# A change to a kernel

A Trainium2 kernel in Tile. Each change is traced through the code before it is run; then its result is given, and at the end why.

## The inputs

From the reference program:

~~~python
D_MODEL = 2048
BATCH = 1
SEQ = 256
DEPTH = 1
N_META = 16
Q_BLOCK = 128
HEAD_DIM = 128
FOX_HEADS = 6
FOX_W = FOX_HEADS * HEAD_DIM
DIFF_HEADS = 4
DIFF_QK = 64
DIFF_V = 128
DIFF_W = DIFF_HEADS * DIFF_V
CONV_CH = 768
CONV_WIDTH = 31
MIX_W = FOX_W + DIFF_W + CONV_CH
D_FF = 5632
FFN_CONV = 3
EPS = 1e-6
SUBLN_EPS = 1e-5
FOX_SCALE = HEAD_DIM ** -0.5
DIFF_SCALE = DIFF_QK ** -0.5
O_FQ = 0
O_FK = O_FQ + FOX_W
O_FV = O_FK + FOX_W
O_FF = O_FV + FOX_W
O_DQ = O_FF + FOX_HEADS
O_DK = O_DQ + DIFF_HEADS * 2 * DIFF_QK
O_DV = O_DK + DIFF_HEADS * 2 * DIFF_QK
O_CG = O_DV + DIFF_W
N_IN = O_CG + 2 * CONV_CH
CHUNK = 64
ROPE_THETA = 500000.0
NEG_INF = -1e30
N_BRANCHES = 2
MLA_HEADS = 8
MLA_NOPE = 128
MLA_ROPE = 64
MLA_V = 128
MLA_Q_RANK = 512
MLA_KV_RANK = 256
DSA_HEADS = 8
DSA_KV_HEADS = 2
DSA_GROUP = DSA_HEADS // DSA_KV_HEADS
DSA_HEAD_DIM = 128
DSA_ROT = DSA_HEAD_DIM // 4
IDX_HEADS = 16
IDX_DIM = 64
IDX_ROT = IDX_DIM // 4
DSA_TOPK_MAX = 256
PEER_HEADS = 8
def setup_inputs(seed=0):
    out = dict(first_inputs(seed))
    for name, value in second_inputs(seed + 1).items():
        if name != "x":
            out[name + "_2"] = value
    return out
def setup_inputs(seed=0):
    import zlib
    import numpy as np
    out = dict(_drawn_inputs(seed))
    spreads = {}
    factors = {'ln_b': 3.564,
     'norm_mix_g_2': 5.789,
     'mla_q_norm_g_2': 8.0,
     'mla_kv_norm_g_2': 8.0,
     'norm_ffn_g_2': 26.897,
     'norm_final_g_2': 31.453}
    for name, (base, spread) in spreads.items():
        noise = np.random.default_rng([zlib.crc32(name.encode()), seed]).standard_normal(out[name].shape)
        drawn = base * np.exp(spread * noise) if base else spread * noise
        out[name] = __import__('jax').numpy.asarray(drawn.astype(out[name].dtype))
    for name, factor in factors.items():
        out[name] = (out[name] * factor).astype(out[name].dtype)
    return out
~~~

## The kernel

This version passes the check below. Parts that the changes do not touch are left out, as marked.

~~~python
from collections import deque
import numpy as np
import concourse.bass as bass
import concourse.tile as tile
from concourse import mybir
F32 = mybir.dt.float32
F32R = mybir.dt.float32r
BF16 = mybir.dt.bfloat16
I32 = mybir.dt.int32
U32 = mybir.dt.uint32
AF = mybir.ActivationFunctionType
OP = mybir.AluOpType
AX = mybir.AxisListType
P = 128
D = 2048
NKT = D // P
T0 = 272
TS = 14
T1 = T0 - TS
T = 256
NEG = -1e30
MARK = -3e38
EPS = 1e-6
SUBLN_EPS = 1e-5
FOX_H, DIFF_H, CONV_T, TAPS = 6, 4, 6, 31
FF_T = 44
MLA_H, DSA_H, IDX_H = 8, 8, 16
PEER_H, TOPK = 8, 16
NE_T = 128
# ... lines 30 to 32 left out
DSA_SCALE = P ** -0.5
# ... lines 34 to 64 left out
S_GU = _order(range(2 * FF_T), range(NKT), 4)
S_DN = _order(range(NKT), range(FF_T), 1)
S_IN2A = _order(range(N2A), range(NKT), 4)
# ... lines 68 to 82 left out
S_PQ = _order(range(PEER_H), range(NKT), 4)
# ... lines 84 to 95 left out
GV = {}
def _gv(name, n):
# ... lines 98 to 107 stand in the diff
    RAHEAD = RAW_BUFS - 1
    SAHEAD = 3
    def __init__(self, nc, raw_pool, split_pool, plan):
# ... lines 111 to 117 stand in the diff
        self.nd += 1
    def _split(self):
        c, half = divmod(self.ns, 2)
        src = self.raw[c][:, 4 * half:4 * half + 4, :]
        hi = self.sp.tile([P, 4, P], F32R, name="whi")
        lo = self.sp.tile([P, 4, P], F32R, name="wlo")
        self.nc.scalar.copy(hi, src)
        self.nc.vector.tensor_tensor(out=lo, in0=src, in1=hi.bitcast(F32), op=OP.subtract)
        self.parts[self.ns] = (hi, lo)
        if half:
            del self.raw[c]
        self.ns += 1
    def next(self):
# ... lines 131 to 137 stand in the diff
class Lanes:
    def __init__(self):
        self.seq, self.par, self.rate, self.credit = {}, [], {}, {}
    def add(self, lane, gen, rate=1.0):
        self.seq.setdefault(lane, deque()).append(gen)
        self.rate.setdefault(lane, rate)
        self.credit.setdefault(lane, 0.0)
# ... lines 145 to 175 left out
    for _ in g:
        pass
def _body(tc, A, out, tap=None, stop=None):
    nc = tc.nc
    V, S, G, PE = nc.vector, nc.scalar, nc.gpsimd, nc.tensor
    PSUM = bass.MemoryType.PSUM
    pools = []
    def open_pool(name, bufs=1, **kw):
        cm = tc.tile_pool(name=name, bufs=bufs, reuse_waits="tile", **kw)
        p = cm.__enter__()
        pools.append((p, cm))
        return p
    def close_pool(p):
        i = next(i for i, (q, _) in enumerate(pools) if q is p)
        pools.pop(i)[1].__exit__(None, None, None)
    base = open_pool("base")
# ... lines 192 to 209 stand in the diff
    accp = open_pool("acc", bufs=4, space=PSUM)
# ... lines 211 to 216 stand in the diff
    cm, cg = chunks("w_mla"), chunks("w_in2b")
    plan += chunks("w_uv") + cm[:4] + cg[:2 * G_FIRST] + cm[4:] + cg[2 * G_FIRST:] + chunks("w_br") + chunks("w_out2") + chunks("w_pq")
    plan += chunks("w_u")
    plan += [A["peer_v"][e * P:(e + 1) * P, c * 1024:(c + 1) * 1024] for e in range(NE_T) for c in range(2)]
    st = Stream(nc, rawp, splitp, plan)
    lanes = Lanes()
# ... lines 223 to 226 left out
        PE.matmul(ps, wh, xh, start=first, stop=False)
        PE.matmul(ps, wh, xl, start=False, stop=False)
        PE.matmul(ps, wl, xh, start=False, stop=last)
    def mmc(ps, wh, wl, xhl, first, last):
        if not last:
            PE.matmul(ps[:, 0:512], wh, xhl, start=first, stop=False)
            PE.matmul(ps[:, 0:T], wl, xhl[:, 0, :], start=False, stop=False)
        else:
            PE.matmul(ps[:, 0:T], wl, xhl[:, 0, :], start=False, stop=False)
            PE.matmul(ps[:, 0:512], wh, xhl, start=False, stop=True)
    def gemm(slots, mm, done, pre=None, after=None):
        left = {}
        for m, _ in slots:
            left[m] = left.get(m, 0) + 1
        total = dict(left)
        live = {}
        for s0 in range(0, len(slots), 4):
            if pre is not None:
                pre(s0 // 4)
            hi, lo = st.next()
            for j, (m, k) in enumerate(slots[s0:s0 + 4]):
                if m not in live:
                    live[m] = accp.tile([P, 512], F32, name="acc")
                first, last = left[m] == total[m], left[m] == 1
                left[m] -= 1
                mm(m, live[m], hi[:, j, :], lo[:, j, :], k, first, last)
                if last:
                    done(m, live.pop(m))
            lanes.pump()
    def evac_sum(pool, ps, dst, scale=1.0):
# ... lines 257 to 280 stand in the diff
    def split(src, hi, lo):
        S.copy(hi, src)
# ... lines 283 to 299 stand in the diff
    cs = stA.tile([70, T0], BF16, name="cs")
    lamv = stA.tile([P, 4, 64], F32, name="lamv")
    neglam = stA.tile([P, 1], F32, name="neglam")
# ... lines 303 to 316 stand in the diff
        t = wk.tile([P, 2, 64], F32, name="lamt", bufs=1)
        V.tensor_tensor(out=t[:, 0, :], in0=lamv[:, 0, :], in1=lamv[:, 1, :], op=OP.mult)
        V.tensor_tensor(out=t[:, 1, :], in0=lamv[:, 2, :], in1=lamv[:, 3, :], op=OP.mult)
# ... lines 320 to 322 left out
        V.tensor_tensor(out=small[:, 4:5], in0=small[:, 3:4], in1=small[:, 2:3], op=OP.subtract)
        V.tensor_scalar(neglam, small[:, 4:5], -LAM_INIT, None, OP.add)
        V.tensor_scalar(gsub, gcol("gsub", 0), 1.0 - LAM_INIT, None, OP.mult)
        yield
    U = {}
    cacc = {}
# ... lines 329 to 356 stand in the diff
        for i in range(2, CONV_T):
            G.tensor_tensor(out=s, in0=s, in1=cacc[i], op=OP.add)
            yield
        ps = accp.tile([P, 512], F32, name="acc")
        PE.matmul(ps[:, 0:T1], ones, s, start=True, stop=True)
# ... lines 362 to 376 stand in the diff
            yield
        for i in range(CONV_T):
            S.activation(cacc[i], cacc[i], AF.Silu, scale=gcol("lng", i), bias=gcol("lnb", i))
        yield
        for i in range(CONV_T):
# ... lines 382 to 385 left out
    def scores1(q, k, i, ps, off, fox_h=None):
# ... lines 387 to 412 left out
        for i, (k0, n) in enumerate(KT1):
# ... lines 414 to 424 left out
        for j, (k0, n) in enumerate(KT1):
# ... lines 426 to 431 left out
        ps = wk.tile([P, 510], F32, name="ptS", bufs=1)
# ... lines 433 to 442 left out
    def fox_head(h, q, k, v):
# ... lines 444 to 446 left out
        p = wk.tile([P, 564], F32, name="P1")
# ... lines 448 to 452 left out
        for i in range(3):
            nq = QT[i][1]
# ... lines 455 to 460 stand in the diff
        yield
        o = pv1(vt, ps)
        yield
        split(o[:, 0:T1], Y[:, 0, h, :], Y[:, 1, h, :])
        ready.add(h)
    def diff_head(h, q, ka, kb, v):
# ... lines 467 to 469 left out
        p1 = wk.tile([P, 564], F32, name="P1")
        p2 = wk.tile([P, 564], F32, name="P1")
# ... lines 472 to 485 left out
        for i in range(3):
            nq = QT[i][1]
            V.reciprocal(st2[0:nq, 6 + i:7 + i], st2[0:nq, 3 + i:4 + i])
# ... lines 489 to 494 stand in the diff
        yield
# ... lines 496 to 508 stand in the diff
        ready.add(6 + h)
    def forget(ps):
        z = wk.tile([FOX_H, T0], F32, name="fz", bufs=1)
        V.tensor_tensor(out=z, in0=ps[0:FOX_H, 0:T0], in1=rstd1[0:FOX_H, :], op=OP.mult)
        V.tensor_scalar(z, z, gcol("bf", 0)[0:FOX_H, :], None, OP.add)
# ... lines 514 to 516 left out
        S.activation(a, a, AF.Exp, scale=-1.0)
        S.activation(a, a, AF.Ln, bias=1.0)
        yield
        V.tensor_scalar(z, z, 0.0, None, OP.min)
        V.tensor_tensor(out=z, in0=z, in1=a, op=OP.subtract)
        V.memset(a, 0.0)
        yield
        c = wk.tile([FOX_H, T0], F32, name="fc", bufs=1)
        V.tensor_tensor_scan(c, z, a, 0.0, OP.add, OP.add)
        yield
        for j in range(3):
            V.tensor_copy(cs[32 * j:32 * j + FOX_H, :], c)
# ... lines 529 to 540 stand in the diff
            t = wk.tile([P, T0], F32, name="gsb")
            V.tensor_tensor(out=t, in0=ps[:, 0:T0], in1=rstd1, op=OP.mult)
            U[i] = u = wk.tile([P, 30 + T0], F32, name="u", bufs=6)
            cacc[i] = wk.tile([P, T1], F32, name="cacc", bufs=6)
            def rest(t=t, u=u, i=i):
                S.activation(t, t, AF.Sigmoid)
                G.memset(u[:, 0:30], 0.0)
                yield
# ... lines 549 to 557 stand in the diff
        elif kind == "ff":
            lanes.post(forget(ps))
        elif kind in ("fq", "dq"):
            t = wk.tile([P, T0], F32, name="q1", bufs=3)
            V.scalar_tensor_tensor(out=t, in0=ps[:, 0:T0], scalar=FOX_SCALE if kind == "fq" else DIFF_SCALE, in1=rstd1,
# ... lines 563 to 565 left out
            t = wk.tile([P, T0], F32, name="k1", bufs=3)
# ... lines 567 to 569 left out
            ta = wk.tile([P, T0], F32, name="k1", bufs=3)
# ... lines 571 to 576 left out
        else:
            t = wk.tile([P, T0], F32, name="v1", bufs=3)
            V.tensor_tensor(out=t, in0=ps[:, 0:T0], in1=rstd1, op=OP.mult)
            if kind == "fv":
                lanes.add("attn", fox_head(i, hold["q"], hold["k"], t))
# ... lines 582 to 610 stand in the diff
    if tap:
        tap("m1", m1)
    if stop == "m1":
# ... lines 614 to 645 stand in the diff
        else:
            mmc(ps, wh, wl, hn2[:, k, :, T1 - T:T1], f, l)
    def gate_done(i, ps):
        w = F["w"]
        g = w.tile([P, T1], F32, name="g", bufs=3)
# ... lines 651 to 660 stand in the diff
        F["s", i] = c
        yield
    def up_done(i, ps):
        w = F["w"]
# ... lines 665 to 669 left out
        V.tensor_tensor(out=u, in0=u, in1=F.pop(("s", i)), op=OP.mult)
        yield
        split(u, F["a"][:, i, 0, :], F["a"][:, i, 1, :])
        F["r", i] = True
    def post_now(gen):
# ... lines 675 to 682 stand in the diff
    def mm_dn(m, ps, wh, wl, k, f, l):
        while ("r", k) not in F:
            lanes.pump_post()
# ... lines 686 to 695 stand in the diff
    if stop == "m2":
        return finish()
    close_pool(wkn)
    close_pool(F["act"])
# ... lines 700 to 730 stand in the diff
    C2 = float(np.float32(2 * np.pi - C1))
    C3 = float(2 * np.pi - C1 - C2)
    MAGIC = 12582912.0
    PI_IN = float(np.nextafter(np.float32(np.pi), np.float32(0)))
    def tables():
# ... lines 736 to 741 stand in the diff
        V.memset(epst[:, 1:2], float(np.pi / 2))
        yield
        for j, kind in enumerate(("mla", "dsa", "idx")):
            r = wb.tile([P, T], F32, name="angr", tag="isc")
            n = wb.tile([P, T], F32, name="angn", tag="isc")
            V.tensor_scalar(r, posf, gcol("freq", j), None, OP.mult)
            V.tensor_scalar(n, r, INV2PI, MAGIC, OP.mult, OP.add)
            V.tensor_scalar(n, n, MAGIC, None, OP.subtract)
            yield
            for c in (C1, C2, C3):
                V.scalar_tensor_tensor(out=r, in0=n, scalar=-c, in1=r, op0=OP.mult, op1=OP.add)
            V.tensor_scalar(r, r, PI_IN, -PI_IN, OP.min, OP.max)
            yield
            sn = stB.tile([P, T], F32, name="sin" + kind)
            co = stB.tile([P, T], F32, name="cos" + kind)
            S.activation(sn, r, AF.Sin, scale=gcol("sign", j))
            S.activation(r, r, AF.Abs)
            S.activation(co, r, AF.Sin, scale=-1.0, bias=epst[:, 1:2])
            tabs[kind] = (sn, co)
            yield
# ... lines 762 to 770 left out
        G.tensor_tensor(out=q[r0:r1, :], in0=q[r0:r1, :], in1=co[r0:r1, :], op=OP.mult)
        G.tensor_tensor(out=q[r0:r1, :], in0=q[r0:r1, :], in1=t[r0:r1, :], op=OP.add)
        yield
    B = {}
    def evac_norm(ps, dst, scale=1.0):
        t = wb.tile([P, T], F32, name="evt")
        S.copy(t, ps[:, T:2 * T])
        V.tensor_tensor(out=t, in0=ps[:, 0:T], in1=t, op=OP.add)
        V.scalar_tensor_tensor(out=dst, in0=t, scalar=scale, in1=rstdx, op0=OP.mult, op1=OP.mult)
# ... lines 780 to 782 left out
    ssq = {}
    def lat_done(i, ps):
        yield from evac_norm(ps, cq[:, i, :])
        grp = "q" if i < 4 else "kv"
        if grp not in ssq:
            ssq[grp] = SumSq(nrm, T, grp)
        ssq[grp].add(cq[:, i, :])
# ... lines 790 to 796 stand in the diff
                V.scalar_tensor_tensor(out=cq[:, j, :], in0=cq[:, j, :], scalar=g, in1=r, op0=OP.mult, op1=OP.mult)
                split(cq[:, j, :], chl[:, j, 0, :], chl[:, j, 1, :])
                yield
            B["lat", grp] = True
    def padded_pair(src, name, r0):
        a = stB.tile([P, T], F32, name=name + "A")
        b = stB.tile([P, T], F32, name=name + "B")
# ... lines 804 to 807 left out
        B[name] = (a, b)
# ... lines 809 to 836 left out
    def rot_done(kind, i, ps):
        name, table, rows, scale = {"dk": ("dk", "dsa", 64, 1.0), "dq": ("dq", "dsa", 64, DSA_SCALE),
# ... lines 839 to 842 left out
        B[kind, i] = t
        yield
    gd = [tc.dram_tile([P, 2, T], F32, name=f"gd{m}") for m in range(NKT)]
    def gate2_done(g, m, ps):
        if g == 0:
            B["g", m] = wb.tile([P, 2, T], F32, name="gt2", bufs=3)
# ... lines 849 to 852 left out
        V.tensor_tensor(out=gt, in0=ps[:, 0:T], in1=t, op=OP.add)
        yield
        G.tensor_tensor(out=gt, in0=gt, in1=rstdx, op=OP.mult)
        yield
        S.activation(gt, gt, AF.Tanh, scale=0.5)
        yield
# ... lines 859 to 864 stand in the diff
        elif kind == "ckv":
# ... lines 866 to 883 left out
    def index_scores(tt):
        n = P * (tt + 1)
        yield from need("ik", *[("iq", j) for j in range(8)])
        acc = wb.tile([P, T], F32, name="isc", bufs=2)[:, 0:n]
# ... lines 888 to 908 left out
        V.tensor_tensor(out=acc, in0=acc, in1=maskB[:, o:o + n], op=OP.add)
# ... lines 910 to 918 left out
    def head2(kind, h):
# ... lines 920 to 932 left out
        ps = atp.tile([P, 512], F32, name="s", bufs=2)
# ... lines 934 to 944 left out
        st_ = wb.tile([P, 6], F32, name="st2")
# ... lines 946 to 948 left out
        V.reciprocal(st_[:, 4:6], st_[:, 2:4])
# ... lines 950 to 955 stand in the diff
        yield
        pt = wb.tile([P, 384], F32, name="pt2", bufs=2)
        S.copy(pt, tp[:, 0:384])
        yield
        o = atp.tile([P, 512], F32, name="o")
        PE.matmul(o[:, 0:T], v[0], pt[:, 0:T], start=True, stop=False)
        PE.matmul(o[:, P:T], v[1], pt[:, T:384], start=False, stop=True)
# ... lines 963 to 970 stand in the diff
        for k in range(2):
            for n in range(2):
                while ("lat", "kv") not in B:
                    lanes.pump_post()
                hi, lo = st.next()
                hi, lo = hi.rearrange("p a b -> p (a b)"), lo.rearrange("p a b -> p (a b)")
# ... lines 977 to 990 left out
    def mla_pair(p):
# ... lines 992 to 995 left out
        def done(m, ps):
# ... lines 997 to 1003 left out
            elif kind == "kn":
# ... lines 1005 to 1007 left out
                lanes.add("attn", head2("mla", h))
            else:
                evac_sum(wb, ps, t, MLA_SCALE)
                B["mlar", p] = t
                lanes.post(rope(t, "mla", 0, 128))
# ... lines 1013 to 1018 stand in the diff
    mm_g = lambda m, ps, wh, wl, k, f, l: mmc(ps, wh, wl, xhl[:, k, :, :], f, l)
    gemm(S_IN2B[:nb], mm_g, done_in2)
    while ("out", 3) not in B:
        lanes.pump()
# ... lines 1023 to 1029 left out
        slot = (8 if m[0] == "b" else 0) + k
# ... lines 1031 to 1039 left out
        V.scalar_tensor_tensor(out=t, in0=g[:, 0, :], scalar=1.0, in1=t, op0=OP.add, op1=OP.mult)
        V.scalar_tensor_tensor(out=b, in0=g[:, 1, :], scalar=1.0, in1=b, op0=OP.add, op1=OP.mult)
        V.tensor_tensor(out=t, in0=t, in1=b, op=OP.add)
        yield
        S.activation(mhl[:, m, 0, :], t, AF.Copy, scale=0.5)
        V.scalar_tensor_tensor(out=mhl[:, m, 1, :], in0=t, scalar=0.5, in1=mhl[:, m, 0, :].bitcast(F32),
                               op0=OP.mult, op1=OP.subtract)
# ... lines 1047 to 1050 left out
    def done_br(m, ps):
        nonlocal mhl
        if mhl is None:
            lanes.drain_post()
# ... lines 1055 to 1065 left out
    if stop == "br":
        lanes.drain_post()
        return finish()
    x3d = [tc.dram_tile([P, T], F32, name=f"x3d{k}") for k in range(NKT)]
    x3hl = None
    ss3 = SumSq(nrm, T, "x3")
    def mm_out2(m, ps, wh, wl, k, f, l):
        while ("mg", k) not in B:
            lanes.pump_post()
        mmc(ps, wh, wl, mhl[:, k, :, :], f, l)
    def x3_done(m, ps):
# ... lines 1077 to 1084 stand in the diff
        G.tensor_tensor(out=res, in0=res, in1=t, op=OP.add)
        yield
# ... lines 1087 to 1093 stand in the diff
    lanes.drain_post()
    if stop == "x3":
        return finish()
    lanes.drain()
    close_pool(wb)
# ... lines 1099 to 1101 left out
    rstd3 = pe.tile([P, T], F32, name="rstd3", bufs=1)
    iota = pe.tile([P, P], F32, name="iota", bufs=1)
    TI = pe.tile([P, 2, T], F32, name="TI", bufs=1)
    ghi = pe.tile([P, T], F32R, name="ghi", bufs=1)
    glo = pe.tile([P, T], F32, name="glo", bufs=1)
# ... lines 1107 to 1114 left out
    K = {}
# ... lines 1116 to 1124 left out
        ps = atp.tile([P, 512], F32, name="s", bufs=2)
# ... lines 1126 to 1141 left out
    def peer_slots():
# ... lines 1143 to 1188 left out
        close_pool(tk)
        K["gp"] = open_pool("gp")
        K["G"] = K["gp"].tile([P, NE_T, T], F32, name="G")
    def gate_matrix():
# ... lines 1193 to 1219 stand in the diff
        V.tensor_tensor(out=t, in0=ps[:, 0:T], in1=t, op=OP.add)
        V.tensor_tensor(out=q, in0=t, in1=rstd3, op=OP.mult)
        lanes.add("peer", peer_head(h, q))
# ... lines 1223 to 1235 stand in the diff
        S.copy(t, ps[:, T:2 * T])
        V.tensor_tensor(out=z, in0=ps[:, 0:T], in1=t, op=OP.add)
        yield
        G.tensor_tensor(out=z, in0=z, in1=rstd3, op=OP.mult)
# ... lines 1240 to 1244 left out
    lanes.drain_post()
    lanes.drain()
    Gm = K["G"]
# ... lines 1248 to 1252 left out
    acc = [[vps.tile([P, 512], F32, name=f"y{tt}{n}") for n in range(4)] for tt in range(2)]
# ... lines 1254 to 1260 left out
        V.tensor_tensor(out=c, in0=c, in1=Gm[:, e, :], op=OP.mult)
# ... lines 1262 to 1267 left out
    def vmm(e, n, tt, hi, lo):
        c = C[e]
        ps = acc[tt][n]
        ch, cl = (c[:, j, tt * P:(tt + 1) * P] for j in range(2))
        hi, lo = hi.rearrange("p a b -> p (a b)"), lo.rearrange("p a b -> p (a b)")
        PE.matmul(ps, ch, hi, start=e == 0, stop=False)
        PE.matmul(ps, cl, hi, start=False, stop=False)
        PE.matmul(ps, ch, lo, start=False, stop=e == NE_T - 1)
    for e in range(NE_T):
# ... lines 1277 to 1286 left out
        if e < NE_T - 1:
            for n in range(4):
                hi, lo = st.next()
# ... lines 1290 to 1293 left out
        else:
            parts = [st.next() for _ in range(4)]
# ... lines 1296 to 1302 left out
    for tt in range(2):
        for n in range(4):
            sq = pe.tile([P, 512], F32, name="fsq", tag="evt")
# ... lines 1306 to 1314 left out
def _const_arrays():
    c = {"ident": np.eye(P, dtype=np.float32)}
    m = np.zeros((P, 564), np.float32)
    for i, (q0, nq) in enumerate(QT):
        nk = KT1[i][0] + KT1[i][1]
# ... lines 1320 to 1330 stand in the diff
        n = P * (tt + 1)
        m[:, P * tt:P * tt + n] = np.where(np.arange(n)[None, :] // 64 <= (tt * P + np.arange(P))[:, None] // 64, 0.0, NEG)
    c["maskB"] = m
    c["iota"] = np.ascontiguousarray(np.broadcast_to(np.arange(P, dtype=np.float32)[None], (P, P)))
    return c
def _chunked(w, slots, index=None):
# ... lines 1337 to 1345 left out
    return out.reshape(n, P, 1024)
def _cols(v):
    return np.ascontiguousarray(v.reshape(-1, P).T)
def _arrays(inputs):
# ... lines 1350 to 1357 stand in the diff
    put("pre_mix", _cols(I["g_pre_mix"][0]))
    put("post_mix", _cols(I["g_post_mix"][0]))
    put("pre_ffn", _cols(I["g_pre_ffn"][0]))
    put("post_ffn", _cols(I["g_post_ffn"][0]))
    put("mix2", _cols(I["norm_mix_g_2"][0]))
# ... lines 1363 to 1403 left out
    o2 = dict(zip(["cq", "ckv", "kr", "dq", "dk", "dv", "iq", "ik", "iw", "g"],
# ... lines 1405 to 1452 left out
def kernel(**inputs):
# ... lines 1454 to 1457 left out
    A = {k: nc.dram_tensor(k, v.shape, mybir.dt.from_np(v.dtype), kind="ExternalInput").ap() for k, v in arrays.items()}
# ... lines 1459 to 1464 left out
~~~

## The check

Each version is built for the chip and then run in the instruction-level simulator with its race detector on. The run must end, and the outputs must be finite and agree with the reference within bounds. A version can fail by a data race, a semaphore race, a deadlock, NaN or inf, wrong values, a read of memory that it has not written, or a refusal by the build. The simulator fills memory that was never written with NaN and refuses most reads of bytes that still belong to an earlier tile. Tile gives a tile its slot at its first write; tiles of one tag take their slots in the order in which the code first writes them, while other ready work may be reordered; a deadlock over slots is found when the kernel is built.

## Change 1, to the kernel above

~~~diff
--- before.py
+++ after.py
@@ -98,10 +98,13 @@
     GV[name] = (GV.get("_n", 0), n)
     GV["_n"] = GV.get("_n", 0) + n
 for _n, _c in [("pre_mix", 16), ("post_mix", 16), ("pre_ffn", 16), ("post_ffn", 16), ("mix2", 16), ("ffn2", 16),
-               ("dw", TAPS * CONV_T), ("bdw", CONV_T), ("lng", CONV_T), ("lnb", CONV_T), ("fconv", 3 * FF_T),
-               ("gsub", 1), ("mq", 4), ("mkv", 2), ("bf", 1), ("freq", 3), ("sign", 3)]:
+               ("mq", 4), ("mkv", 2), ("freq", 3), ("sign", 3)]:
     _gv(_n, _c)
 NGV = GV["_n"]
+for _n, _c in [("dw", TAPS * CONV_T), ("bdw", CONV_T), ("lng", CONV_T), ("lnb", CONV_T), ("fconv", 3 * FF_T),
+               ("gsub", 1), ("bf", 1)]:
+    _gv(_n, _c)
+NGV_ALL = GV["_n"]
 RAW_BUFS = 3
 G_FIRST = 10
 class Stream:
@@ -111,7 +114,7 @@
         self.nc, self.rp, self.sp, self.plan = nc, raw_pool, split_pool, plan
         self.i = self.nd = self.ns = 0
         self.raw, self.parts = {}, {}
-    def _load(self):
+    def load(self):
         t = self.rp.tile([P, 8, P], F32, name="raw")
         self.nc.sync.dma_start(t.rearrange("p a b -> p (a b)"), self.plan[self.nd])
         self.raw[self.nd] = t
@@ -131,7 +134,7 @@
         i = self.i
         self.i += 1
         while self.nd < len(self.plan) and self.nd <= i // 2 + self.RAHEAD:
-            self._load()
+            self.load()
         while self.ns < 2 * len(self.plan) and self.ns <= i + self.SAHEAD:
             self._split()
         return self.parts.pop(i)
@@ -192,18 +195,16 @@
     ident = base.tile([P, P], F32, name="ident")
     ones = base.tile([P, P], F32, name="ones")
     gv = base.tile([P, NGV], F32, name="gv")
-    epst = base.tile([P, 2], F32, name="epst")
+    epst = base.tile([P, 4], F32, name="epst")
     identb = base.tile([P, P], BF16, name="identb")
-    S.dma_start(gv, A["gv"])
-    S.dma_start(ident, A["ident"])
+    S.dma_start(gv, A["gv"][:, 0:NGV])
     V.memset(ones, 1.0)
     V.memset(epst[:, 0:1], EPS)
     V.memset(epst[:, 1:2], SUBLN_EPS)
-    V.tensor_copy(identb, ident)
     def gcol(name, i):
         o, n = GV[name]
         assert i < n
-        return gv[:, o + i:o + i + 1]
+        return gv[:, o + i:o + i + 1] if o < NGV else gv1[:, o - NGV + i:o - NGV + i + 1]
     rawp = open_pool("raw", bufs=RAW_BUFS)
     splitp = open_pool("split", bufs=4)
     bigx = open_pool("bigx")
@@ -211,6 +212,8 @@
     atp = open_pool("att", bufs=1, space=PSUM)
     ring = open_pool("ring", bufs=4, side="right")
     nrm = open_pool("nrm", bufs=2, side="right")
+    g1p = open_pool("g1p", bufs=1, side="right")
+    gv1 = g1p.tile([P, NGV_ALL - NGV], F32, name="gv1")
     def chunks(name):
         return [A[name][i] for i in range(A[name].shape[0])]
     plan = chunks("w_in1") + chunks("w_out1") + chunks("w_gu") + chunks("w_dn") + chunks("w_in2a")
@@ -257,24 +260,61 @@
         t = pool.tile([P, T], F32, name="evt")
         S.activation(t, ps[:, T:2 * T], AF.Copy, scale=scale)
         V.scalar_tensor_tensor(out=dst, in0=ps[:, 0:T], scalar=scale, in1=t, op0=OP.mult, op1=OP.add)
+    def warm_sqrt():
+        S.activation(epst[:, 2:3], epst[:, 0:1], AF.Sqrt)
     class SumSq:
-        def __init__(self, pool, n, name):
+        def __init__(self, pool, n, name, acc=None):
             self.pool, self.n = pool, n
-            self.acc = pool.tile([P, n], F32, name="ssacc" + name, tag="ssacc")
+            self.acc = acc if acc is not None else pool.tile([P, n], F32, name="ssacc" + name, tag="ssacc")
             self.first = True
-        def add(self, src):
+            self.sq = deque()
+        def square(self, src):
             if self.first:
                 S.activation(self.acc, src, AF.Square)
                 self.first = False
                 return
-            sq = self.pool.tile([P, self.n], F32, name="sq")
-            S.activation(sq, src, AF.Square)
-            G.tensor_tensor(out=self.acc, in0=self.acc, in1=sq, op=OP.add)
+            self.sq.append(self.pool.tile([P, self.n], F32, name="sq", bufs=4))
+            S.activation(self.sq[-1], src, AF.Square)
+        def accumulate(self):
+            if self.sq:
+                G.tensor_tensor(out=self.acc, in0=self.acc, in1=self.sq.popleft(), op=OP.add)
+        def add(self, src):
+            self.square(src)
+            self.accumulate()
+        def total(self, ps):
+            parts = [self.acc] + list(self.sq)
+            self.sq.clear()
+            for i, t in enumerate(parts):
+                PE.matmul(ps[:, 0:self.n], ones, t, start=i == 0, stop=i == len(parts) - 1)
+        def newton(self, dst, ps, count, eps):
+            self.total(ps)
+            v = self.pool.tile([P, self.n], F32, name="std", bufs=1)
+            t = self.pool.tile([P, self.n], F32, name="sq", bufs=4)
+            V.tensor_scalar(v, ps[:, 0:self.n], 1.0 / count, eps, OP.mult, OP.add)
+            V.tensor_scalar(dst.bitcast(I32), v.bitcast(I32), -0.5, float(0x5F3759DF), OP.mult, OP.add)
+            for _ in range(3):
+                V.tensor_tensor(out=t, in0=dst, in1=dst, op=OP.mult)
+                V.scalar_tensor_tensor(out=t, in0=t, scalar=-0.5, in1=v, op0=OP.mult, op1=OP.mult)
+                V.scalar_tensor_tensor(out=dst, in0=t, scalar=1.5, in1=dst, op0=OP.add, op1=OP.mult)
         def rstd(self, dst, ps, count, eps_i=0):
-            PE.matmul(ps[:, 0:self.n], ones, self.acc, start=True, stop=True)
-            std = self.pool.tile([P, self.n], F32, name="std")
+            self.total(ps)
+            std = self.pool.tile([P, self.n], F32, name="std", bufs=1)
             S.activation(std, ps[:, 0:self.n], AF.Sqrt, bias=epst[:, eps_i:eps_i + 1], scale=1.0 / count)
             V.reciprocal(dst, std)
+    def skewed(n, *stages, last=None):
+        most = max(ahead for _, ahead in stages)
+        def pre(s):
+            for v in (range(-most, 1) if s == 0 else (s,)):
+                for f, ahead in stages:
+                    if 0 <= v + ahead < n:
+                        f(v + ahead)
+            if s == n - 2 and last is not None:
+                last()
+        return pre
+    def split_hi(src, g, hi):
+        S.activation(hi, src, AF.Identity, scale=g)
+    def split_lo(src, g, hi, lo):
+        V.scalar_tensor_tensor(out=lo, in0=src, scalar=g, in1=hi.bitcast(F32), op0=OP.mult, op1=OP.subtract)
     def split_scaled(src, g, hi, lo):
         S.activation(hi, src, AF.Identity, scale=g)
         V.scalar_tensor_tensor(out=lo, in0=src, scalar=g, in1=hi.bitcast(F32), op0=OP.mult, op1=OP.subtract)
@@ -283,17 +323,26 @@
         V.tensor_tensor(out=lo, in0=src, in1=hi.bitcast(F32), op=OP.subtract)
     stA = open_pool("stA")
     wk = open_pool("wkA", bufs=2)
-    hn = stA.tile([P, 2, NKT, T0], F32R, name="hn")
+    hn = stA.tile([P, 2, NKT, T0], F32R, name="hn", tag="hn")
     Y = bigx.tile([P, 2, NKT, T1], F32R, name="Y", tag="X")
     rstd1 = stA.tile([P, T0], F32, name="rstd1")
     ss1 = SumSq(wk, T0, "1")
-    def prep_x(k):
-        xt = ring.tile([P, T0], F32, name="res")
-        S.dma_start(xt, A["x0T"][k])
-        split_scaled(xt, gcol("pre_mix", k), hn[:, 0, k, :], hn[:, 1, k, :])
-        ss1.add(xt)
-    for k in range(3):
-        prep_x(k)
+    x0 = stA.tile([P, NKT, T0], F32, name="x0")
+    for k0, k1, n in ((0, 2, 1), (2, 4, 1), (4, 8, 1), (8, 12, 0), (12, 16, 0)):
+        nc.sync.dma_start(x0[:, k0:k1, :], A["x0T"][:, k0:k1, :])
+        for _ in range(n):
+            st.load()
+    def x_hi(k):
+        split_hi(x0[:, k, :], gcol("pre_mix", k), hn[:, 0, k, :])
+        ss1.square(x0[:, k, :])
+    def x_lo(k):
+        split_lo(x0[:, k, :], gcol("pre_mix", k), hn[:, 0, k, :], hn[:, 1, k, :])
+        ss1.accumulate()
+    def once(key, f):
+        if key not in hold:
+            hold[key] = True
+            f()
+    hold = {}
     maskA = stA.tile([P, 102 + 190 + 272], BF16, name="maskA")
     selq = stA.tile([70, FOX_H, T0], BF16, name="selq")
     selk = stA.tile([70, FOX_H, 88], BF16, name="selk")
@@ -303,14 +352,17 @@
     gsub = stA.tile([P, 1], F32, name="gsub")
     small = stA.tile([P, 8], F32, name="small")
     def consts_a():
-        mf = wk.tile([P, 564], F32, name="mf", bufs=1)
+        S.dma_start(gv1, A["gv"][:, NGV:NGV_ALL])
+        S.dma_start(ident, A["ident"])
+        V.tensor_copy(identb, ident)
+        mf = wk.tile([P, 564], F32, name="mf", tag="P1")
         S.dma_start(mf, A["maskA"])
         V.tensor_copy(maskA, mf)
-        sf = wk.tile([70, FOX_H, T0 + 88], F32, name="sf", bufs=1)
+        sf = wk.tile([70, FOX_H], F32, name="sf", bufs=1)
         S.dma_start(sf, A["selA"])
         yield
-        V.tensor_copy(selq, sf[:, :, 0:T0])
-        V.tensor_copy(selk, sf[:, :, T0:T0 + 88])
+        V.tensor_copy(selq, sf.unsqueeze(2).broadcast_to([70, FOX_H, T0]))
+        V.tensor_scalar(selk, sf.unsqueeze(2).broadcast_to([70, FOX_H, 88]), -1.0, None, OP.mult)
         V.memset(cs, 0.0)
         yield
         S.dma_start(lamv, A["lamv"])
@@ -329,28 +381,29 @@
     conv_done = set()
     def conv_dve(i):
         acc, u = cacc[i], U[i]
-        o = GV["dw"][0] + i * TAPS
-        V.tensor_scalar(acc, u[:, TS:TS + T1], gv[:, o:o + 1], gcol("bdw", i), OP.mult, OP.add)
+        o = GV["dw"][0] - NGV + i * TAPS
+        V.tensor_scalar(acc, u[:, TS:TS + T1], gv1[:, o:o + 1], gcol("bdw", i), OP.mult, OP.add)
         yield
         for k in range(1, TAPS):
-            V.scalar_tensor_tensor(out=acc, in0=u[:, TS + k:TS + k + T1], scalar=gv[:, o + k:o + k + 1], in1=acc,
+            V.scalar_tensor_tensor(out=acc, in0=u[:, TS + k:TS + k + T1], scalar=gv1[:, o + k:o + k + 1], in1=acc,
                                    op0=OP.mult, op1=OP.add)
             if k % 2 == 0:
                 yield
         conv_done.add(i)
     def conv_pool(i):
         acc, u = cacc[i], U[i]
-        o = GV["dw"][0] + i * TAPS
-        S.activation(acc, u[:, TS:TS + T1], AF.Identity, scale=gv[:, o:o + 1], bias=gcol("bdw", i))
+        o = GV["dw"][0] - NGV + i * TAPS
+        S.activation(acc, u[:, TS:TS + T1], AF.Identity, scale=gv1[:, o:o + 1], bias=gcol("bdw", i))
         for k in range(1, TAPS):
             pr = wk.tile([P, T1], F32, name="pr", bufs=2)
-            S.activation(pr, u[:, TS + k:TS + k + T1], AF.Identity, scale=gv[:, o + k:o + k + 1])
+            S.activation(pr, u[:, TS + k:TS + k + T1], AF.Identity, scale=gv1[:, o + k:o + k + 1])
             G.tensor_tensor(out=acc, in0=acc, in1=pr, op=OP.add)
             yield
         conv_done.add(i)
     def conv_ln():
         while len(conv_done) < CONV_T:
             yield
+        lanes.rate["conv"] = 1.0
         s = wk.tile([P, T1], F32, name="lns", bufs=1)
         G.tensor_tensor(out=s, in0=cacc[0], in1=cacc[1], op=OP.add)
         yield
@@ -362,15 +415,15 @@
         mean = wk.tile([P, T1], F32, name="lnm", bufs=1)
         S.activation(mean, ps[:, 0:T1], AF.Copy, scale=1.0 / 768)
         yield
-        ss = SumSq(wk, T1, "ln")
+        ss = SumSq(nrm, T1, "ln", wk.tile([P, T1], F32, name="lnacc", bufs=1))
         for i in range(CONV_T):
             G.tensor_tensor(out=cacc[i], in0=cacc[i], in1=mean, op=OP.subtract)
             yield
             ss.add(cacc[i])
             yield
         ps = accp.tile([P, 512], F32, name="acc")
-        r = wk.tile([P, T1], F32, name="lnr", bufs=1)
-        ss.rstd(r, ps, 768)
+        r = wk.tile([P, T1], F32, name="lnr", tag="lns", bufs=1)
+        ss.newton(r, ps, 768, EPS)
         yield
         for i in range(CONV_T):
             V.tensor_tensor(out=cacc[i], in0=cacc[i], in1=r, op=OP.mult)
@@ -455,6 +508,7 @@
             V.reciprocal(st_[0:nq, 6 + i:7 + i], st_[0:nq, 3 + i:4 + i])
             V.tensor_scalar(pvw[i], pvw[i], st_[0:nq, 6 + i:7 + i], None, OP.mult)
         yield
+        yield
         pt = transpose_p1(pvw)
         yield
         ps = evac_p1(pt)
@@ -489,6 +543,7 @@
             V.tensor_scalar(st2[0:nq, i:i + 1], st2[0:nq, 6 + i:7 + i], neglam[0:nq, :], None, OP.mult)
             V.scalar_tensor_tensor(out=w1[i], in0=w2[i], scalar=st2[0:nq, i:i + 1], in1=w1[i], op0=OP.mult, op1=OP.add)
         yield
+        yield
         pt = transpose_p1(w1)
         yield
         ps = evac_p1(pt)
@@ -496,13 +551,13 @@
         o = pv1(vt, ps)
         yield
         os_ = wk.tile([P, T1], F32, name="dos", bufs=1)
-        ss = SumSq(wk, T1, "ln")
+        ss = SumSq(nrm, T1, "ln")
         S.copy(os_, o[:, 0:T1])
         ss.add(os_)
         yield
         r = wk.tile([P, T1], F32, name="lnr", bufs=1)
         o = atp.tile([P, 512], F32, name="o")
-        ss.rstd(r, o, P, 1)
+        ss.newton(r, o, P, SUBLN_EPS)
         yield
         V.scalar_tensor_tensor(out=os_, in0=os_, scalar=gsub, in1=r, op0=OP.mult, op1=OP.mult)
         split(os_, Y[:, 0, 6 + h, :], Y[:, 1, 6 + h, :])
@@ -529,12 +584,11 @@
             if j < 2:
                 V.tensor_tensor(out=c, in0=c, in1=cs[32 * j:32 * j + FOX_H, :], op=OP.subtract)
             yield
-    hold = {}
     def done_in1(m, ps):
         kind, i = TILES_IN1[m]
         if kind == "a":
             hold["a"] = hold.get("a", {})
-            t = wk.tile([P, T0], F32, name="asb", bufs=3)
+            t = wk.tile([P, T0], F32, name="asb", bufs=2)
             V.tensor_tensor(out=t, in0=ps[:, 0:T0], in1=rstd1, op=OP.mult)
             hold["a"][i] = t
         elif kind == "gt":
@@ -549,9 +603,9 @@
                 V.tensor_tensor(out=u[:, 30:], in0=hold["a"].pop(i), in1=t, op=OP.mult)
                 yield
                 if i in (1, 4):
-                    lanes.add("convP", conv_pool(i))
+                    lanes.add("convP", conv_pool(i), 0.5)
                 else:
-                    lanes.add("conv", conv_dve(i))
+                    lanes.add("conv", conv_dve(i), 0.5)
                 if i == CONV_T - 1:
                     lanes.add("conv", conv_ln())
             lanes.post(rest())
@@ -582,29 +636,27 @@
             else:
                 lanes.add("attn", diff_head(i, hold["q"], hold["k"], hold["k2"], t))
     lanes.add("misc", consts_a())
-    def pre_in1(s):
-        if 3 <= s + 3 < NKT:
-            prep_x(s + 3)
-        if s == 14:
-            ps = atp.tile([P, 512], F32, name="o")
-            ss1.rstd(rstd1, ps, D)
     gemm(S_IN1, lambda m, ps, wh, wl, k, f, l: mm3(ps[:, 0:T0], wh, wl, hn[:, 0, k, :], hn[:, 1, k, :], f, l),
-         done_in1, pre_in1)
+         done_in1, skewed(NKT, (x_hi, 4), (x_lo, 3), last=lambda: ss1.rstd(rstd1, atp.tile([P, 512], F32, name="o"), D)))
     if tap:
         lanes.drain_post()
         lanes.drain()
         tap("Y", Y)
     if stop == "Y":
         return finish()
-    m1 = wk.tile([P, NKT, T1], F32, name="m1", bufs=1)
+    m1 = stA.tile([P, NKT, T1], F32, name="m1", tag="hn")
     ssm = SumSq(nrm, T1, "m")
     def mm_out1(m, ps, wh, wl, k, f, l):
         while k not in ready:
             lanes.pump()
         mm3(ps[:, 0:T1], wh, wl, Y[:, 0, k, :], Y[:, 1, k, :], f, l)
     def done_out1(m, ps):
+        if m == NKT - 2:
+            warm_sqrt()
         S.copy(m1[:, m, :], ps[:, 0:T1])
-        ssm.add(m1[:, m, :])
+        ssm.square(m1[:, m, :])
+        if m < NKT - 1:
+            ssm.accumulate()
     gemm(S_OUT1, mm_out1, done_out1)
     lanes.drain_post()
     lanes.drain()
@@ -614,32 +666,27 @@
         return finish()
     rm = nrm.tile([P, T1], F32, name="rstd")
     ssm.rstd(rm, atp.tile([P, 512], F32, name="o"), D)
+    hres = open_pool("hres", bufs=1, side="right")
+    h1 = hres.tile([P, NKT, T1], F32, name="h1")
     hn2 = bigx.tile([P, NKT, 2, T1], F32R, name="hn2", tag="X")
-    h1d = [tc.dram_tile([P, T], F32, name=f"h1d{k}") for k in range(NKT)]
     ssh = SumSq(nrm, T1, "h")
     rstd2 = nrm.tile([P, T1], F32, name="rstd")
-    def prep_h1(k):
-        res = ring.tile([P, T1], F32, name="res")
-        S.dma_start(res, A["x0T"][k][:, TS:T0])
+    def h1_add(k):
         V.scalar_tensor_tensor(out=m1[:, k, :], in0=m1[:, k, :], scalar=gcol("post_mix", k), in1=rm, op0=OP.mult, op1=OP.mult)
-        G.tensor_tensor(out=res, in0=res, in1=m1[:, k, :], op=OP.add)
-        split_scaled(res, gcol("pre_ffn", k), hn2[:, k, 0, :], hn2[:, k, 1, :])
-        ssh.add(res)
-        S.dma_start(h1d[k], res[:, T1 - T:T1])
+        (V if k < 2 else G).tensor_tensor(out=h1[:, k, :], in0=x0[:, k, TS:T0], in1=m1[:, k, :], op=OP.add)
+    def h1_hi(k):
+        split_hi(h1[:, k, :], gcol("pre_ffn", k), hn2[:, k, 0, :])
+        ssh.square(h1[:, k, :])
+    def h1_lo(k):
+        split_lo(h1[:, k, :], gcol("pre_ffn", k), hn2[:, k, 0, :], hn2[:, k, 1, :])
+        ssh.accumulate()
     F = {}
-    def pre_gu(s):
-        if s == 0:
-            prep_h1(0)
-            prep_h1(1)
-        if s + 2 < NKT:
-            prep_h1(s + 2)
-        if s == NKT - 2:
-            ssh.rstd(rstd2, atp.tile([P, 512], F32, name="o"), D)
-            close_pool(wk)
-            close_pool(stA)
-            F["act"] = open_pool("act")
-            F["w"] = open_pool("wkF", bufs=2)
-            F["a"] = F["act"].tile([P, FF_T, 2, T], F32R, name="act")
+    def ffn_pools():
+        close_pool(wk)
+        close_pool(stA)
+        F["act"] = open_pool("act")
+        F["w"] = open_pool("wkF", bufs=2)
+        F["a"] = F["act"].tile([P, FF_T, 2, T], F32R, name="act")
     def mm_gu(m, ps, wh, wl, k, f, l):
         if m % 2 == 0:
             mm3(ps[:, 0:T1], wh, wl, hn2[:, k, 0, :], hn2[:, k, 1, :], f, l)
@@ -651,10 +698,10 @@
         V.tensor_tensor(out=g, in0=ps[:, 0:T1], in1=rstd2, op=OP.mult)
         yield
         c = w.tile([P, T], F32, name="c", bufs=3)
-        o = GV["fconv"][0] + 3 * i
-        S.activation(c, g[:, 0:T], AF.Identity, scale=gv[:, o:o + 1])
-        V.scalar_tensor_tensor(out=c, in0=g[:, 1:1 + T], scalar=gv[:, o + 1:o + 2], in1=c, op0=OP.mult, op1=OP.add)
-        V.scalar_tensor_tensor(out=c, in0=g[:, 2:2 + T], scalar=gv[:, o + 2:o + 3], in1=c, op0=OP.mult, op1=OP.add)
+        o = GV["fconv"][0] - NGV + 3 * i
+        S.activation(c, g[:, 0:T], AF.Identity, scale=gv1[:, o:o + 1])
+        V.scalar_tensor_tensor(out=c, in0=g[:, 1:1 + T], scalar=gv1[:, o + 1:o + 2], in1=c, op0=OP.mult, op1=OP.add)
+        V.scalar_tensor_tensor(out=c, in0=g[:, 2:2 + T], scalar=gv1[:, o + 2:o + 3], in1=c, op0=OP.mult, op1=OP.add)
         yield
         S.activation(c, c, AF.Silu)
         G.tensor_tensor(out=c, in0=c, in1=rstd2[:, T1 - T:T1], op=OP.mult)
@@ -675,8 +722,10 @@
         if next(gen, lanes) is not lanes:
             lanes.post(gen)
     def done_gu(m, ps):
+        once("rstd2", ffn_pools)
         post_now(gate_done(m // 2, ps) if m % 2 == 0 else up_done(m // 2, ps))
-    gemm(S_GU, mm_gu, done_gu, pre_gu)
+    gemm(S_GU, mm_gu, done_gu, skewed(NKT, (h1_add, 5), (h1_hi, 4), (h1_lo, 3),
+                                         last=lambda: ssh.rstd(rstd2, atp.tile([P, 512], F32, name="o"), D)))
     wkn = F["w"]
     m2 = None
     ssm2 = SumSq(nrm, T, "m2")
@@ -686,10 +735,14 @@
         mmc(ps, wh, wl, F["a"][:, k, :, :], f, l)
     def done_dn(m, ps):
         nonlocal m2
+        if m == NKT - 2:
+            warm_sqrt()
         if m2 is None:
             m2 = bigx.tile([P, NKT, T], F32, name="m2", tag="X")
         evac_sum(wkn, ps, m2[:, m, :])
-        ssm2.add(m2[:, m, :])
+        ssm2.square(m2[:, m, :])
+        if m < NKT - 1:
+            ssm2.accumulate()
     gemm(S_DN, mm_dn, done_dn)
     if tap:
         tap("m2", m2)
@@ -700,31 +753,33 @@
     rm2 = nrm.tile([P, T], F32, name="rstd")
     ssm2.rstd(rm2, atp.tile([P, 512], F32, name="o"), D)
     stB = open_pool("stB")
-    wb = open_pool("wkB", bufs=2)
+    wb = None
     x2d = [tc.dram_tile([P, T], F32, name=f"x2d{k}") for k in range(NKT)]
     xhl = stB.tile([P, NKT, 2, T], F32R, name="xhl2", tag="xhl")
     ssx = SumSq(nrm, T, "x2")
     rstdx = nrm.tile([P, T], F32, name="rstd")
-    def prep_x2(k):
-        res = ring.tile([P, T], F32, name="res")
-        S.dma_start(res, h1d[k])
+    def x2_add(k):
+        res = h1[:, k, T1 - T:T1]
         V.scalar_tensor_tensor(out=m2[:, k, :], in0=m2[:, k, :], scalar=gcol("post_ffn", k), in1=rm2, op0=OP.mult, op1=OP.mult)
-        G.tensor_tensor(out=res, in0=res, in1=m2[:, k, :], op=OP.add)
-        split_scaled(res, gcol("mix2", k), xhl[:, k, 0, :], xhl[:, k, 1, :])
-        ssx.add(res)
-        S.dma_start(x2d[k], res)
+        (V if k < 2 else G).tensor_tensor(out=res, in0=res, in1=m2[:, k, :], op=OP.add)
+    def x2_hi(k):
+        res = h1[:, k, T1 - T:T1]
+        split_hi(res, gcol("mix2", k), xhl[:, k, 0, :])
+        ssx.square(res)
+    def x2_lo(k):
+        res = h1[:, k, T1 - T:T1]
+        split_lo(res, gcol("mix2", k), xhl[:, k, 0, :], xhl[:, k, 1, :])
+        ssx.accumulate()
+        nc.sync.dma_start(x2d[k], res)
         if tap:
             tap(f"x2_{k}", res)
-    def pre_in2(s):
-        if s == 0:
-            prep_x2(0)
-            prep_x2(1)
-        if s + 2 < NKT:
-            prep_x2(s + 2)
-        if s == NKT - 2:
-            ssx.rstd(rstdx, atp.tile([P, 512], F32, name="o"), D)
+    def in2_pools():
+        nonlocal wb
+        close_pool(hres)
+        close_pool(g1p)
+        wb = open_pool("wkB", bufs=2)
+        lanes.add("misc", tables())
     tabs = {}
-    posf = wb.tile([P, 384], F32, name="posf", tag="pt2")[:, 0:T]
     maskB = stB.tile([P, 384], BF16, name="maskB")
     INV2PI = float(np.float32(1.0 / (2 * np.pi)))
     C1 = 6.28125
@@ -736,6 +791,7 @@
         mf = wb.tile([P, 384], F32, name="mfB", tag="P2")
         S.dma_start(mf, A["maskB"])
         V.tensor_copy(maskB, mf)
+        posf = wb.tile([P, 384], F32, name="posf", tag="pt2")[:, 0:T]
         posi = wb.tile([P, 384], I32, name="posi", tag="P2")[:, 0:T]
         S.dma_start(posi, A["pos"])
         V.tensor_copy(posf, posi)
@@ -790,7 +846,7 @@
         yield
         if i in (3, 5):
             r = wb.tile([P, T], F32, name="latr", bufs=1)
-            ssq[grp].rstd(r, atp.tile([P, 512], F32, name="o"), 512 if i == 3 else 256)
+            ssq[grp].newton(r, atp.tile([P, 512], F32, name="o"), 512 if i == 3 else 256, EPS)
             yield
             for j in (range(4) if i == 3 else range(4, 6)):
                 g = gcol("mq", j) if j < 4 else gcol("mkv", j - 4)
@@ -859,6 +915,7 @@
         if g == 1:
             S.dma_start(gd[m], B.pop(("g", m)))
     def done_in2(m, ps):
+        once("rstdx", in2_pools)
         kind, i = TILES_IN2[m]
         if kind == "cq":
             post_now(lat_done(i, ps))
@@ -950,6 +1007,7 @@
         for tt in range(2):
             V.tensor_scalar(pv[tt], pv[tt], st_[:, 4 + tt:5 + tt], None, OP.mult)
         yield
+        yield
         tp = atp.tile([P, 512], F32, name="pt")
         for j in range(3):
             PE.transpose(tp[:, j * P:(j + 1) * P], p[:, j * P:(j + 1) * P], ident)
@@ -963,8 +1021,9 @@
         yield
         split(o[:, 0:T], OH["o"][:, slot, 0, :], OH["o"][:, slot, 1, :])
         B["out", slot] = True
-    lanes.add("misc", tables())
-    gemm(S_IN2A, lambda m, ps, wh, wl, k, f, l: mmc(ps, wh, wl, xhl[:, k, :, :], f, l), done_in2, pre_in2)
+    gemm(S_IN2A, lambda m, ps, wh, wl, k, f, l: mmc(ps, wh, wl, xhl[:, k, :, :], f, l), done_in2,
+         skewed(NKT, (x2_add, 5), (x2_hi, 4), (x2_lo, 3),
+                                last=lambda: ssx.rstd(rstdx, atp.tile([P, 512], F32, name="o"), D)))
     def mla_v():
         vA = stB.tile([P, 2, MLA_H * P], F32, name="vA")
         pss = {(tt, n): accp.tile([P, 512], F32, name="acc") for n in range(2) for tt in range(2)}
@@ -1013,6 +1072,7 @@
         gemm(S_MLA, mm, done)
     mla_pair(0)
     mla_pair(1)
+    lanes.rate["attn"] = 1.5
     for h in range(DSA_H):
         lanes.add("attn", head2("dsa", h))
     nb = G_FIRST * NKT
@@ -1077,8 +1137,10 @@
         nonlocal x3hl
         if x3hl is None:
             x3hl = bigx.tile([P, NKT, 2, T], F32R, name="x3hl", tag="X")
-        res = ring.tile([P, T], F32, name="res")
-        S.dma_start(res, x2d[m])
+        for j in (range(0, 3) if m == 0 else range(m + 2, min(m + 3, NKT))):
+            B["res", j] = ring.tile([P, T], F32, name="res")
+            nc.sync.dma_start(B["res", j], x2d[j])
+        res = B.pop(("res", m))
         t = wb.tile([P, T], F32, name="bra", bufs=2)
         evac_sum(wb, ps, t)
         yield
@@ -1087,7 +1149,7 @@
         split_scaled(res, gcol("ffn2", m), x3hl[:, m, 0, :], x3hl[:, m, 1, :])
         B["x3", m] = True
         ss3.add(res)
-        S.dma_start(x3d[m], res)
+        nc.sync.dma_start(x3d[m], res)
         if tap:
             tap(f"x3_{m}", res)
     gemm(S_OUT2, mm_out2, lambda m, ps: post_now(x3_done(m, ps)))
@@ -1193,27 +1255,36 @@
         Gm = K["G"]
         gh = ghi.bitcast(F32)
         def onehots(t):
-            o2 = pe.tile([P, P], F32R, name="o2", bufs=2)
+            o2 = pe.tile([P, P], F32R, name="o2", bufs=3)
             mv = pe.tile([P, 2, P], F32R, name="mv", bufs=2)
-            V.tensor_scalar(o2, iota, TI[:, 1, t:t + 1], None, OP.is_equal)
-            G.tensor_scalar(mv[:, 0, :], iota, TI[:, 0, t:t + 1], gh[:, t:t + 1], OP.is_equal, OP.mult)
-            G.tensor_scalar(mv[:, 1, :], iota, TI[:, 0, t:t + 1], glo[:, t:t + 1], OP.is_equal, OP.mult)
-            return o2, mv
-        prev = None
-        for t in range(0, T, 2):
-            ps = atp.tile([P, 512], F32, name="s", bufs=2)
-            for j in range(2):
-                o2, mv = onehots(t + j)
+            G.tensor_scalar(o2, iota, TI[:, 1, t:t + 1], None, OP.is_equal)
+            o1 = pe.tile([P, P], F32, name="o1", bufs=2)
+            G.tensor_scalar(o1, iota, TI[:, 0, t:t + 1], None, OP.is_equal)
+            return o2, mv, o1
+        def scaled(t, o2, mv, o1):
+            S.activation(mv[:, 0, :], o1, AF.Identity, scale=gh[:, t:t + 1])
+            S.activation(mv[:, 1, :], o1, AF.Identity, scale=glo[:, t:t + 1])
+        oh, ps = {}, {}
+        for t in range(T + 3):
+            if t < T:
+                oh[t] = onehots(t)
+            if 0 <= t - 1 < T:
+                scaled(t - 1, *oh[t - 1])
+            u = t - 2
+            if 0 <= u < T:
+                if u % 2 == 0:
+                    ps[u] = atp.tile([P, 512], F32, name="s", bufs=2)
+                o2, mv, _ = oh.pop(u)
+                PE.matmul(ps[u - u % 2][:, (u % 2) * T:(u % 2 + 1) * T], o2, mv.rearrange("p a b -> p (a b)"), start=True, stop=True)
+            if t >= 4 and t % 2 == 0:
+                collect(Gm, ps.pop(t - 4), t - 4)
+            yield
+            if t % 4 == 3:
                 yield
-                PE.matmul(ps[:, j * T:(j + 1) * T], o2, mv.rearrange("p a b -> p (a b)"), start=True, stop=True)
-            if prev is not None:
-                collect(*prev)
-            prev = (Gm, ps, t)
-        yield
-        collect(*prev)
     def collect(Gm, ps, t):
         V.tensor_reduce(Gm[:, :, t:t + 2].rearrange("p e t -> p t e"), ps.rearrange("p (t h e) -> p t e h", t=2, h=2), AX.X, OP.add)
     def pq_done(h, ps):
+        once("rstd3", peer_pools)
         q = tk.tile([P, T], F32, name="pq", bufs=PEER_H)
         t = pe.tile([P, T], F32, name="evt")
         S.copy(t, ps[:, T:2 * T])
@@ -1223,13 +1294,11 @@
         if h == PEER_H - 1:
             lanes.add("peer", peer_slots())
             lanes.add("peer", gate_matrix())
-    def pre_pq(s):
-        if s == NKT - 2:
-            ss3.rstd(rstd3, atp.tile([P, 512], F32, name="o"), D)
-            close_pool(nrm)
-            close_pool(ring)
+    def peer_pools():
+        close_pool(nrm)
+        close_pool(ring)
     mm_x3 = lambda m, ps, wh, wl, k, f, l: mmc(ps, wh, wl, x3hl[:, k, :, :], f, l)
-    gemm(S_PQ, mm_x3, pq_done, pre_pq)
+    gemm(S_PQ, mm_x3, pq_done, lambda s: ss3.rstd(rstd3, atp.tile([P, 512], F32, name="o"), D) if s == 6 else None)
     def a_done(e, ps):
         z = pe.tile([P, T], F32, name="z", bufs=3)
         t = pe.tile([P, T], F32, name="evt")
@@ -1320,11 +1389,10 @@
         mo = [0, 102, 292][i]
         m[:nq, mo:mo + nk] = np.where(np.arange(nk)[None, :] <= (TS + q0 + np.arange(nq))[:, None], 0.0, NEG)
     c["maskA"] = m
-    s = np.zeros((70, FOX_H, T0 + 88), np.float32)
+    s = np.zeros((70, FOX_H), np.float32)
     for h in range(FOX_H):
         for j in range(3):
-            s[32 * j + h, h, :T0] = 1.0
-            s[32 * j + h, h, T0:] = -1.0
+            s[32 * j + h, h] = 1.0
     c["selA"] = s
     m = np.zeros((P, 384), np.float32)
     for tt in range(2):
@@ -1350,8 +1418,8 @@
     I = {k: np.asarray(v) for k, v in inputs.items()}
     a = _const_arrays()
     h0 = np.concatenate([I["meta_tokens"], I["x"][0]], 0)
-    a["x0T"] = np.ascontiguousarray(h0.T.reshape(NKT, P, T0))
-    gvec = np.zeros((P, NGV), np.float32)
+    a["x0T"] = np.ascontiguousarray(h0.T.reshape(NKT, P, T0).transpose(1, 0, 2))
+    gvec = np.zeros((P, NGV_ALL), np.float32)
     def put(name, v):
         o, n = GV[name]
         gvec[:v.shape[0], o:o + n] = v
~~~

### Trace

1. Hunks in order.
 - `GV` is split into `gv` (108 columns) and `gv1` (338 columns); `_load` becomes `load`.
 - `epst` grows to 4 columns, and the ident load moves into `consts_a`.
 - `SumSq` gets a queue of squares, `total` and `newton`; `skewed`, `split_hi`, `split_lo` and `warm_sqrt` are new.
 - `x0` sits resident in `stA`; selA shrinks to [70, 6]; conv reads `gv1`; the LN buffers are retagged; `asb` has 2 bufs.
 - `m1` shares tag "hn"; `h1` is resident in `hres`; the pool swaps move to the first `done`.
 - x2 is made in place in `h1`; `wb` opens late; `posf` moves.
 - x3 prefetches residuals; the one-hots are pipelined over Pool, Act and PE; the host arrays follow.

2. Columns. 6*16 + 4 + 2 + 3 + 3 = 108 = NGV. The second list is 186 + 6 + 6 + 6 + 132 + 1 + 1 = 338. `gcol` picks `gv1` for `o >= NGV`, and the raw uses subtract NGV (`GV["dw"][0] - NGV + i * TAPS`, `GV["fconv"][0] - NGV + 3 * i`). The host vector has NGV_ALL columns and `put` takes its offsets from the same `GV`, so both DMAs cut it consistently.

3. Is `gv1` written before it is read? `S.dma_start(gv1, ...)` is in the first segment of `consts_a`, pumped during the first gemm quads. The first readers are the conv, `bf` and `gsub` code, which needs a finished `done_in1` at s=15 or a later segment of the same generator. Ident and identb stand in the same first segment, and transposes come later. After `close_pool(g1p)` the printed gcol names are mq, mkv, freq, sign and ffn2, all below 108.

4. Stream preload. Three `st.load()` calls give nd=3 with three raw slots. `next` at i=0 has `nd <= 2` false, so it loads nothing; splits 0..3 use chunks 0 and 1. At i=2, chunk 3 is loaded into chunk 0's slot, whose two splits are already issued. No fourth load precedes a split.

5. `skewed` for IN1, n=16. At s=0, v runs -4..0: x_hi does 0..4, x_lo does 0..3. At s=1: hi 5, lo 4. At s=11: hi 15; at s=12: lo 15; s=14 calls `last`. The matmul at s=0 reads k=0, at s=7 k=7 (written through 10), at s=15 k=15. With ahead 5, v begins at -5, and h1_add(5) precedes h1_hi(4) and h1_lo(3). The x0 DMAs cover 0..15 without a gap, and the host transpose gives [P, NKT, T0].

6. Are sums of squares lost or counted twice? hi(0) writes acc, hi(1) queues a square, lo(0) pops it, and so on; hi(15) is popped by lo(14), and lo(15) finds an empty queue. For `ssm` and `ssm2`, m=15 stays queued, and `total` runs two matmuls, start on i=0 and stop on i=1, over acc and that square. Both land in one accumulation group in a fresh bank. All 16 terms count once.

7. `newton`. For v=1 the bits are 1065353216; times -0.5 plus 1597463007 is about 1064786399. VectorE converts integers to fp32, so the seed is off by at most tens of ulps, a relative error near 1e-5. The recurrence is y*(1.5 - 0.5*v*y*y); seed error 3.4% goes to about 2e-3, 5e-6, then fp32 noise. Eps is kept: EPS for LN and latents, SUBLN_EPS for diff. Only one input comes from PSUM, and outputs are SBUF.

8. Slots in `nrm`. Could `ssm`'s accumulator block the diff heads' "ssacc"? Tile assigns at first write, which is `done_out1(0)`; `mm_out1` needs every k in `ready` before that, so each head's accumulator user is already in the code. conv_ln has its own `lnacc`. `std` with bufs=1 is used within one unyielded run. `lnr` under tag "lns" first writes after the matmul that read `s`.

9. Tags in stA. `m1` [16,258] fp32 is 16512 bytes in hn's 34816. Its first write waits for the last IN1 matmul, earlier in code. x0 and m1 are last read by h1_add(15) at s=10, while `ffn_pools` runs at the first `done_gu`, s=15.

10. SBUF while hres and wkA coexist. Base about 1.7 KB, raw 12288, split 16384, bigx 33024, stA about 60.4 KB, right side 4096 + 9288 + 1352 + 16512. That is about 155 KB of about 212,800 bytes, leaving about 58 KB for wkA. Printed wkA tags add to roughly 53 KB; some tags stand in omitted lines, so the total cannot be formed. This stays a risk. The FFN phase holds 90112 of act instead of stA and leaves about 28 KB for wkF.

11. selA. `sf` [70,6] broadcast with step 0 gives 1.0 on rows 32j+h and 0 elsewhere; selk is its negative. The values match the old array.

12. x2 in place. V or Pool writes `h1[:, k, T1-T:]`, Act and V read it, then the sync DMA reads it; all are tile accesses, so a later pool's tile on bytes of `hres` waits for the users of those bytes. Right-side closing is hres then g1p, later nrm and ring: last opened first. Left side: stB opened, then wb.

13. Does `wb` or `tabs` get used too early? `tables()` is added at the first done. It has about a dozen yields, against 4 quads for each later tile. The rope's guard and lane bookkeeping are in omitted lines. `posf` is now local to its only printed user, and its first write precedes the angle reads.

14. x3 residuals. m=0 loads 0,1,2; m=1 loads 3; m=13 loads 15; m=14 and 15 load none. Each `B.pop(("res", m))` finds its key. The fifth load reuses res0's slot, of four; its users do not depend on the fifth load and stand ahead of it in the code, since the dones come 4 quads apart, so no cycle closes.

15. Gate pipeline. At t: one-hots t, scale t-1, matmul t-2. `o2` needs three live and has 3; `o1` and `mv` need two and have 2. `ps(t-2)` opens while ps(t-4) is collected: two of two. The last collect is 254 at t=258, inside range(259). The second start=True in a bank clears bits, not the finished half's data. Multiplying a 0/1 one-hot by ghi on ScalarE is exact, and Pool touches SBUF only.

16. `asb` at 2 bufs holds if at most two "a" tiles wait for their gates; the tile order is omitted, and no printed line breaks this. `warm_sqrt` reads written column 0 and writes unused column 2. The pq `rstd` at s=6 follows `drain_post`, and the pools close at the first `pq_done`, after it.

17. Weighing: no printed line gives a certain fault. The riskiest new access is the late pool handover around `h1`, closed by `once("rstdx", in2_pools)` running after x2_lo(15) at s=12. The leftover doubts are the wkA space and the omitted tile order, both build matters. A pass is the forecast.

Verdict before the run: it passes the check (chance of passing: 75 in 100).

### Result

The version passed the check.

## Why change 1 passed

A near version deadlocked:

~~~text
DeadlockException: Deadlock detected!
Tile raw_4441 (needed by I-4442, InstDMACopy from kernel.py::119) is waiting for a slot of tag 'raw' (without tag= or offset=, a tile's tag is its name) of pool 'raw' (bufs=3); all of that tag's slots are held by raw_4212, raw_4269, raw_4329.
Tile lnr_4253 (needed by I-4259, InstTensorScalarPtr from kernel.py::294) is waiting for a slot of tag 'lnr' (without tag= or offset=, a tile's tag is its name) of pool 'wkA' (bufs=1); all of that tag's slots are held by lnr_4123.
If the tiles on a line above must be live at the same time, raise bufs= for their tag or give some of them another tag.
  line 1528, in kernel: with tile.TileContext(nc) as tc:
~~~

From that version to this one:

~~~diff
--- before.py
+++ after.py
@@ -423,5 +423,5 @@
             yield
         ps = accp.tile([P, 512], F32, name="acc")
-        r = wk.tile([P, T1], F32, name="lnr", bufs=1)
+        r = wk.tile([P, T1], F32, name="lnr", tag="lns", bufs=1)
         ss.newton(r, ps, 768, EPS)
         yield
~~~

The tightest place is the result tile `r` of `conv_ln`. It is written by `newton`, then read after a yield by `V.tensor_tensor(out=cacc[i], in0=cacc[i], in1=r, op=OP.mult)`. `diff_head`, in lane "attn", writes its own `lnr` with bufs=1 and reads it after a yield, so the two lanes can interleave.

In the near version both use the single `lnr` slot of wkA. Its message has lnr_4253 waiting at an InstTensorScalarPtr while lnr_4123 holds that slot, and the next raw load waiting on three held raw tiles. Likely one lane's write in `newton` stands ahead of the other lane's remaining reads of `r`. The splits that free `raw` also use VectorE. The message does not say which lane owns which tile.

`tag="lns"` takes `conv_ln` off that slot. Its only printed partner is then `s`, last read by `PE.matmul(ps[:, 0:T1], ones, s, start=True, stop=True)`, ahead of the new first write. `lnr` is left to the diff heads, which share one lane.

The rule is in the message: tiles of one tag share its slots, and tiles live together need more bufs or another tag. The old kernel shared `lnr` too and passed; likely its unhalved conv rate kept the two uses apart (not run).

On a chip. No chip run of this version is shown, and a pass in the simulator leaves that open.

The trace in hindsight. The forecast was right. Step 8 decided the critical place, but only half of it: it noted that `lnr` under tag "lns" first writes after the matmul that read `s`. It did not compare `conv_ln` with `diff_head`, the lanes that would otherwise compete for one `lnr` slot. Step 17 put the main risk in the `h1` pool handover instead. Steps 10, 13 and 16 rested partly on left-out lines: the wkA total, the rope guard and the tile order. The pass settles the space doubt, the `asb` count and the early use of `wb` for this build and simulator.

To carry over. When lane rates or generator timing change, list every bufs=1 tag written in two lanes and read after a yield; give one lane another tag whose earlier tile has had its last read before the new first write.
